# Attention pair-edge schedule: order of the q/k transposes, sample softmax, probability transposes, maxima and weighting between head pairs

A Trainium2 kernel in raw Bass, reviewed for correctness before it was run.

## The reference

~~~python
import jax, jax.numpy as jnp
from jax import lax
import numpy as np
D_MODEL = 1024
BATCH = 1
SEQ = 1024
DEPTH = 1
DEC_BATCH = 1
DEC_SEQ = 64
PAST_LEN = 2048
CHUNK = 64
D_RNN = 1024
N_RNN_HEADS = 16
RNN_BLOCK = D_RNN // N_RNN_HEADS
CONV_W = 4
LRU_C = 8.0
N_HEADS = 16
HEAD_DIM = 64
D_ATTN = N_HEADS * HEAD_DIM
Q_BLOCK = 128
N_GROUPS = 4
EXPERTS_PER_GROUP = 8
N_EXPERTS = N_GROUPS * EXPERTS_PER_GROUP
TOP_K = 2
D_EXPERT = 512
MOE_BLOCK = 128
EPS = 1e-6
NEG_INF = -1e30
D_IN = 2 * D_RNN + 3 * D_ATTN + N_HEADS + 2 * D_MODEL
SPLIT_POINTS = (D_RNN, 2 * D_RNN, 2 * D_RNN + D_ATTN, 2 * D_RNN + 2 * D_ATTN, 2 * D_RNN + 3 * D_ATTN,
                2 * D_RNN + 3 * D_ATTN + N_HEADS, 2 * D_RNN + 3 * D_ATTN + N_HEADS + D_MODEL)
kernel_name = "hawk_fox_hier_moe_stream_step"
def _rmsnorm(x, g):
    xf = x.astype(jnp.float32)
    y = xf * lax.rsqrt(jnp.mean(xf * xf, axis=-1, keepdims=True) + EPS)
    return (y * g.astype(jnp.float32)).astype(x.dtype)
def _lru_combine(left, right):
    a1, b1 = left
    a2, b2 = right
    return a1 * a2, a2 * b1 + b2
def _rg_lru(u, h0, w_a, b_a, w_x, b_x, lru_lambda):
    B, T, _ = u.shape
    ub = u.reshape(B, T, N_RNN_HEADS, RNN_BLOCK)
    r = jax.nn.sigmoid((jnp.einsum('bthi,hij->bthj', ub, w_a).reshape(B, T, D_RNN) + b_a).astype(jnp.float32))
    i = jax.nn.sigmoid((jnp.einsum('bthi,hij->bthj', ub, w_x).reshape(B, T, D_RNN) + b_x).astype(jnp.float32))
    log_a = -LRU_C * r * jax.nn.softplus(-lru_lambda.astype(jnp.float32))
    a = jnp.exp(log_a)
    b = jnp.sqrt(-jnp.expm1(2.0 * log_a)) * (i * u.astype(jnp.float32))
    b = b.at[:, 0].add(a[:, 0] * h0.astype(jnp.float32))
    _, h = lax.associative_scan(_lru_combine, (a, b), axis=1)
    return h, h[:, -1]
def _fox_attention(q, k, v, c_q, c_k, past):
    B, T, H, DH = q.shape
    qb = min(Q_BLOCK, T)
    nb = T // qb
    k_pos = jnp.arange(k.shape[1])
    ckT = c_k.transpose(0, 2, 1)[:, :, None, :]
    scale = HEAD_DIM ** -0.5
    def block(args):
        q_blk, cq_blk, q_pos = args
        s = jnp.einsum('bqhd,bkhd->bhqk', q_blk, k).astype(jnp.float32) * scale
        s = s + cq_blk.astype(jnp.float32).transpose(0, 2, 1)[..., None] - ckT
        s = jnp.where(k_pos[None, :] <= q_pos[:, None], s, NEG_INF)
        p = jax.nn.softmax(s, axis=-1)
        return jnp.einsum('bhqk,bkhd->bqhd', p.astype(v.dtype), v)
    q_r = q.reshape(B, nb, qb, H, DH).transpose(1, 0, 2, 3, 4)
    cq_r = c_q.reshape(B, nb, qb, H).transpose(1, 0, 2, 3)
    pos_r = (past + jnp.arange(T)).reshape(nb, qb)
    out = lax.map(block, (q_r, cq_r, pos_r))
    return out.transpose(1, 0, 2, 3, 4).reshape(B, T, H, DH)
def _grouped_experts(xf, eid, gate, w_gate_e, w_up_e, w_down_e):
    N, D = xf.shape
    A = N * TOP_K
    flat_e = eid.reshape(-1)
    order = jnp.argsort(flat_e)
    se = flat_e[order]
    tok = (order // TOP_K).astype(jnp.int32)
    counts = jnp.bincount(flat_e, length=N_EXPERTS)
    padded = (counts + MOE_BLOCK - 1) // MOE_BLOCK * MOE_BLOCK
    start = jnp.cumsum(counts) - counts
    pend = jnp.cumsum(padded)
    pstart = pend - padded
    dest = pstart[se] + jnp.arange(A) - start[se]
    nblk = (A + MOE_BLOCK - 1) // MOE_BLOCK + N_EXPERTS
    R = nblk * MOE_BLOCK
    row_tok = jnp.full((R,), N, jnp.int32).at[dest].set(tok)
    row_gate = jnp.zeros((R,), xf.dtype).at[dest].set(gate.reshape(-1)[order].astype(xf.dtype))
    blk_e = jnp.minimum(jnp.searchsorted(pend, jnp.arange(nblk) * MOE_BLOCK, side='right'), N_EXPERTS - 1)
    xpad = jnp.concatenate([xf, jnp.zeros((1, D), xf.dtype)], axis=0)
    xb = xpad[row_tok].reshape(nblk, MOE_BLOCK, D)
    def expert_block(args):
        xblk, e = args
        hdn = jax.nn.silu(xblk @ w_gate_e[e]) * (xblk @ w_up_e[e])
        return hdn @ w_down_e[e]
    yb = lax.map(expert_block, (xb, blk_e)).reshape(R, D)
    y = jnp.zeros((N + 1, D), xf.dtype).at[row_tok].add(yb * row_gate[:, None])
    return y[:N]
def _hier_moe(h, w_route_group, b_route_group, w_route_expert, b_route_expert, w_gate_e, w_up_e, w_down_e):
    B, T, D = h.shape
    xf = h.reshape(-1, D)
    N = xf.shape[0]
    g_logits = (xf @ w_route_group).astype(jnp.float32) + b_route_group.astype(jnp.float32)
    g_prob = jax.nn.softmax(g_logits, axis=-1)
    grp = jnp.argmax(g_logits, axis=-1)
    g_w = jnp.take_along_axis(g_prob, grp[:, None], axis=1)
    e_logits = ((xf @ w_route_expert).astype(jnp.float32) + b_route_expert.astype(jnp.float32)).reshape(N, N_GROUPS, EXPERTS_PER_GROUP)
    e_in = jnp.take_along_axis(e_logits, grp[:, None, None], axis=1)[:, 0]
    top_v, top_i = lax.top_k(e_in, TOP_K)
    gate = jax.nn.softmax(top_v, axis=-1) * g_w
    eid = grp[:, None] * EXPERTS_PER_GROUP + top_i
    return _grouped_experts(xf, eid, gate, w_gate_e, w_up_e, w_down_e).reshape(B, T, D)
def _layer(x, conv_hist, h0, k_hist, v_hist, lf_hist,
           norm1_g, w_in, conv_w, conv_b, w_a, b_a, w_x, b_x, lru_lambda, b_f, q_norm_g, k_norm_g,
           w_rnn_out, w_attn_out, w_o, norm2_g, w_route_group, b_route_group, w_route_expert, b_route_expert,
           w_gate_e, w_up_e, w_down_e):
    B, T, _ = x.shape
    P = k_hist.shape[1]
    xn = _rmsnorm(x, norm1_g)
    z = xn @ w_in
    u_x, u_g, q, k, v, f_logit, g_rnn, g_attn = jnp.split(z, SPLIT_POINTS, axis=-1)
    conv_in = jnp.concatenate([conv_hist.astype(u_x.dtype), u_x], axis=1)
    conv_out = lax.conv_general_dilated(conv_in, conv_w.astype(u_x.dtype)[:, None, :], (1,), 'VALID',
                                        dimension_numbers=('NWC', 'WIO', 'NWC'),
                                        feature_group_count=D_RNN) + conv_b
    new_conv = conv_in[:, -(CONV_W - 1):]
    h_seq, h_last = _rg_lru(conv_out, h0, w_a, b_a, w_x, b_x, lru_lambda)
    rnn_y = (jax.nn.gelu(u_g) * h_seq.astype(x.dtype)) @ w_rnn_out
    q = _rmsnorm(q.reshape(B, T, N_HEADS, HEAD_DIM), q_norm_g)
    k = _rmsnorm(k.reshape(B, T, N_HEADS, HEAD_DIM), k_norm_g)
    v = v.reshape(B, T, N_HEADS, HEAD_DIM)
    lf = jax.nn.log_sigmoid(f_logit.astype(jnp.float32) + b_f.astype(jnp.float32))
    k_all = jnp.concatenate([k_hist.astype(k.dtype), k], axis=1)
    v_all = jnp.concatenate([v_hist.astype(v.dtype), v], axis=1)
    c_all = jnp.cumsum(jnp.concatenate([lf_hist.astype(jnp.float32), lf], axis=1), axis=1)
    attn = _fox_attention(q, k_all, v_all, c_all[:, P:], c_all, P)
    attn_y = attn.reshape(B, T, D_ATTN) @ w_attn_out
    x = x + (jax.nn.sigmoid(g_rnn) * rnn_y + jax.nn.sigmoid(g_attn) * attn_y) @ w_o
    x = x + _hier_moe(_rmsnorm(x, norm2_g), w_route_group, b_route_group, w_route_expert, b_route_expert,
                      w_gate_e, w_up_e, w_down_e)
    return x, new_conv, h_last, k, v, lf
def setup_inputs(seed: int = 0) -> dict:
    key = jax.random.key(seed)
    ks = jax.random.split(key, 32)
    n = jax.random.normal
    L = DEPTH
    u = jax.random.uniform(ks[14], (L, D_RNN), minval=0.9, maxval=0.999)
    a0 = u ** (1.0 / LRU_C)
    return {
        "x_prompt": n(ks[0], (BATCH, SEQ, D_MODEL), jnp.float32),
        "x_sample": n(ks[1], (DEC_BATCH, DEC_SEQ, D_MODEL), jnp.float32),
        "cache_k": n(ks[2], (L, DEC_BATCH, PAST_LEN, N_HEADS, HEAD_DIM), jnp.float32),
        "cache_v": n(ks[3], (L, DEC_BATCH, PAST_LEN, N_HEADS, HEAD_DIM), jnp.float32),
        "cache_logf": jax.nn.log_sigmoid(3.0 + n(ks[4], (L, DEC_BATCH, PAST_LEN, N_HEADS), jnp.float32)),
        "state_conv": n(ks[5], (L, DEC_BATCH, CONV_W - 1, D_RNN), jnp.float32),
        "state_rglru": 0.5 * n(ks[6], (L, DEC_BATCH, D_RNN), jnp.float32),
        "norm1_g": 1.0 + 0.05 * n(ks[7], (L, D_MODEL), jnp.float32),
        "w_in": n(ks[8], (L, D_MODEL, D_IN), jnp.float32) * D_MODEL ** -0.5,
        "conv_w": n(ks[9], (L, CONV_W, D_RNN), jnp.float32) * CONV_W ** -0.5,
        "conv_b": 0.01 * n(ks[10], (L, D_RNN), jnp.float32),
        "w_a": n(ks[11], (L, N_RNN_HEADS, RNN_BLOCK, RNN_BLOCK), jnp.float32) * RNN_BLOCK ** -0.5,
        "b_a": 0.01 * n(ks[12], (L, D_RNN), jnp.float32),
        "w_x": n(ks[13], (L, N_RNN_HEADS, RNN_BLOCK, RNN_BLOCK), jnp.float32) * RNN_BLOCK ** -0.5,
        "b_x": 0.01 * n(ks[15], (L, D_RNN), jnp.float32),
        "lru_lambda": jnp.log(a0) - jnp.log1p(-a0),
        "b_f": 3.0 + 0.1 * n(ks[16], (L, N_HEADS), jnp.float32),
        "q_norm_g": 1.0 + 0.05 * n(ks[17], (L, HEAD_DIM), jnp.float32),
        "k_norm_g": 1.0 + 0.05 * n(ks[18], (L, HEAD_DIM), jnp.float32),
        "w_rnn_out": n(ks[19], (L, D_RNN, D_MODEL), jnp.float32) * D_RNN ** -0.5,
        "w_attn_out": n(ks[20], (L, D_ATTN, D_MODEL), jnp.float32) * D_ATTN ** -0.5,
        "w_o": n(ks[21], (L, D_MODEL, D_MODEL), jnp.float32) * D_MODEL ** -0.5,
        "norm2_g": 1.0 + 0.05 * n(ks[22], (L, D_MODEL), jnp.float32),
        "w_route_group": n(ks[23], (L, D_MODEL, N_GROUPS), jnp.float32) * D_MODEL ** -0.5,
        "b_route_group": 0.01 * n(ks[24], (L, N_GROUPS), jnp.float32),
        "w_route_expert": n(ks[25], (L, D_MODEL, N_EXPERTS), jnp.float32) * D_MODEL ** -0.5,
        "b_route_expert": 0.01 * n(ks[26], (L, N_EXPERTS), jnp.float32),
        "w_gate_e": n(ks[27], (L, N_EXPERTS, D_MODEL, D_EXPERT), jnp.float32) * D_MODEL ** -0.5,
        "w_up_e": n(ks[28], (L, N_EXPERTS, D_MODEL, D_EXPERT), jnp.float32) * D_MODEL ** -0.5,
        "w_down_e": n(ks[29], (L, N_EXPERTS, D_EXPERT, D_MODEL), jnp.float32) * D_EXPERT ** -0.5,
    }
def reference(x_prompt, x_sample, cache_k, cache_v, cache_logf, state_conv, state_rglru,
              norm1_g, w_in, conv_w, conv_b, w_a, b_a, w_x, b_x, lru_lambda, b_f, q_norm_g, k_norm_g,
              w_rnn_out, w_attn_out, w_o, norm2_g, w_route_group, b_route_group, w_route_expert, b_route_expert,
              w_gate_e, w_up_e, w_down_e):
    Bp = x_prompt.shape[0]
    yp, ys = x_prompt, x_sample
    kp, vp, lfp, cvp, hp = [], [], [], [], []
    kss, vss, lfs, cvs, hs = [], [], [], [], []
    for l in range(DEPTH):
        lp = (norm1_g[l], w_in[l], conv_w[l], conv_b[l], w_a[l], b_a[l], w_x[l], b_x[l], lru_lambda[l], b_f[l],
              q_norm_g[l], k_norm_g[l], w_rnn_out[l], w_attn_out[l], w_o[l], norm2_g[l],
              w_route_group[l], b_route_group[l], w_route_expert[l], b_route_expert[l],
              w_gate_e[l], w_up_e[l], w_down_e[l])
        yp, c1, h1, k1, v1, f1 = _layer(
            yp, jnp.zeros((Bp, CONV_W - 1, D_RNN), yp.dtype), jnp.zeros((Bp, D_RNN), jnp.float32),
            jnp.zeros((Bp, 0, N_HEADS, HEAD_DIM), yp.dtype), jnp.zeros((Bp, 0, N_HEADS, HEAD_DIM), yp.dtype),
            jnp.zeros((Bp, 0, N_HEADS), jnp.float32), *lp)
        ys, c2, h2, k2, v2, f2 = _layer(
            ys, state_conv[l], state_rglru[l], cache_k[l], cache_v[l], cache_logf[l], *lp)
        kp.append(k1); vp.append(v1); lfp.append(f1); cvp.append(c1); hp.append(h1)
        kss.append(k2); vss.append(v2); lfs.append(f2); cvs.append(c2); hs.append(h2)
    return (yp, ys,
            jnp.stack(kp), jnp.stack(vp), jnp.stack(lfp), jnp.stack(cvp), jnp.stack(hp),
            jnp.stack(kss), jnp.stack(vss), jnp.stack(lfs), jnp.stack(cvs), jnp.stack(hs))
_drawn_inputs = setup_inputs
def setup_inputs(seed=0):
    import zlib
    import numpy as np
    out = dict(_drawn_inputs(seed))
    spreads = {}
    factors = {'cache_logf': 3.377,
     'b_a': 8.0,
     'b_x': 8.0,
     'q_norm_g': 2.942,
     'b_route_expert': 4.407,
     'b_route_group': 7.313}
    for name, (base, spread) in spreads.items():
        noise = np.random.default_rng([zlib.crc32(name.encode()), seed]).standard_normal(out[name].shape)
        drawn = base * np.exp(spread * noise) if base else spread * noise
        out[name] = __import__('jax').numpy.asarray(drawn.astype(out[name].dtype))
    for name, factor in factors.items():
        out[name] = (out[name] * factor).astype(out[name].dtype)
    return out
~~~

## The kernel before

This version passed the check below.

Parts that the change does not touch are left out, as marked.

~~~python
import concourse.bass as bass
from concourse import mybir
from contextlib import ExitStack
F32 = mybir.dt.float32
F32R = mybir.dt.float32r
BF16 = mybir.dt.bfloat16
I32 = mybir.dt.int32
U32 = mybir.dt.uint32
ALU = mybir.AluOpType
ACT = mybir.ActivationFunctionType
X_AXIS = mybir.AxisListType.X
P = 128
D = 1024
KT = D // P
T_PROMPT, T_SAMPLE, PAST = 1024, 64, 2048
T_ALL = T_PROMPT + T_SAMPLE
PT = T_PROMPT // P
NT = PT + 1
T_PAD = NT * P
CHUNKS = ((0, 512), (512, 512), (1024, T_SAMPLE))
BANK = 512
N_THIRDS, THIRD = 3, 364
T_WIDE = N_THIRDS * THIRD
CONV_W = 4
LRU_C = 8.0
HEADS, HD = 16, 64
PAIRS = HEADS // 2
PAST_TILES = PAST // P
KV_SAMPLE = PAST + T_SAMPLE
GROUPS, PER_GROUP = 4, 8
EXPERTS = GROUPS * PER_GROUP
F_EXP = 512
FT = F_EXP // P
TOP_K = 2
CAP = 96
OVER_MAX = TOP_K * T_ALL // CAP
BLOCKS_MAX = (EXPERTS + OVER_MAX + 1) // 2 * 2
SLOTS = BLOCKS_MAX * CAP
EPS = 1e-6
NEG = -1e30
QKV = 3 * P
COL_X, COL_G, COL_Q, COL_K, COL_V = 0, D, 2 * D, 3 * D, 4 * D
COL_F = 5 * D
COL_GATE_RNN = COL_F + HEADS
COL_GATE_ATTN = COL_GATE_RNN + D
V_NORM1, V_CONV, V_CONVB, V_BA, V_BX, V_LAM, V_H0, V_HIST = 0, 1, 5, 6, 7, 8, 9, 10
N_VEC = 13
# ... lines 48 to 79 left out
def normalize(nc, g):
    with ExitStack() as ctx:
        sb = lambda name, shape, dt=F32: ctx.enter_context(nc.sbuf_tensor(name, shape, dt))
# ... lines 83 to 90 left out
        turned = ctx.enter_context(nc.psum_tensor("turned", [P, 2, KT, P], F32))
        vec_ps = ctx.enter_context(nc.psum_tensor("vec_ps", [P, P], F32))
# ... lines 93 to 192 left out
def forget_gates(nc, g):
    with ExitStack() as ctx:
        sb = lambda name, shape, dt=F32: ctx.enter_context(nc.sbuf_tensor(name, shape, dt))
# ... lines 196 to 204 left out
        f_ps = ctx.enter_context(nc.psum_tensor("f_ps", [P, BANK], F32))
        new_ps = ctx.enter_context(nc.psum_tensor("new_ps", [HEADS, 3 * BANK], F32))
        past_ps = ctx.enter_context(nc.psum_tensor("past_ps", [HEADS, PAST], F32))
# ... lines 208 to 213 left out
        F = NT * HEADS
# ... lines 215 to 305 left out
def recurrent(nc, g):
    GATE_UNITS = 2 * len(CHUNKS)
    X_CLEARS, Y_CLEARS = 6, 3
    X_ROWS, Y_ROWS = (SLOTS + CAP) // (KT * X_CLEARS), (SLOTS - EXPERTS * CAP) // (KT * Y_CLEARS)
    assert X_ROWS <= P and Y_ROWS <= P
    assert X_ROWS * X_CLEARS * KT == SLOTS + CAP and Y_ROWS * Y_CLEARS * KT == SLOTS - EXPERTS * CAP
    with ExitStack() as ctx:
        sb = lambda name, shape, dt=F32: ctx.enter_context(nc.sbuf_tensor(name, shape, dt))
# ... lines 314 to 319 left out
        H = CONV_W - 1
# ... lines 321 to 326 left out
        ux_ps = ctx.enter_context(nc.psum_tensor("ux_ps", [P, N_THIRDS, BANK], F32))
        ug_ps = ctx.enter_context(nc.psum_tensor("ug_ps", [P, N_THIRDS, BANK], F32))
        gate_ps = ctx.enter_context(nc.psum_tensor("gate_ps", [P, 2, BANK], F32))
# ... lines 330 to 339 left out
        V_STEPS, A_STEPS = 19, 15
        with nc.Block() as block:
# ... lines 342 to 375 left out
            def _(pool):
                nc.gpsimd.memset(zrows[:, :], 0.0).then_inc(zrows_ready, 1)
                pool.wait_ge(zrows_ready, 1)
                with pool.Fori(0, KT) as c:
                    pool.wait_ge(ux_ready, c + 1)
                    alone(pool, g)
                    for table, start, rows, n in ((g.slot_x, 0, X_ROWS, X_CLEARS), (g.slot_y, EXPERTS * CAP, Y_ROWS, Y_CLEARS)):
                        for j in range(n):
                            pool.dma_start(table[bass.ds(c * (n * rows) + (start + j * rows), rows), :], zrows[0:rows, :])\
                                .then_inc(g.slots_cleared, 16)
                    pool.wait_ge(step_done, c + 2)
# ... lines 387 to 392 left out
            def _(pe):
# ... lines 394 to 401 left out
                with pe.Fori(0, KT) as c:
# ... lines 403 to 410 left out
                    for m in range(GATE_UNITS):
                        c0, n = CHUNKS[m % 3]
                        pe.wait_ge(gate_taken, c * GATE_UNITS + max(m - 1, 0) + 1)
                        last = nc.tensor.matmul(gate_ps[:, m % 2, 0:n], bd[:, m // 3, :], u_sb[:, c0:c0 + n],
                                                start=True, stop=True)
# ... lines 416 to 526 left out
def project(nc, g, sems, call, branch, w_out, gate_col, add, tag):
    with ExitStack() as ctx:
        sb = lambda name, shape, dt=F32: ctx.enter_context(nc.sbuf_tensor(tag + name, shape, dt))
# ... lines 530 to 534 left out
        gate_ps = ctx.enter_context(nc.psum_tensor(tag + "_gate_ps", [P, N_THIRDS, BANK], F32))
        proj_ps = ctx.enter_context(nc.psum_tensor(tag + "_proj_ps", [P, N_THIRDS, BANK], F32))
# ... lines 537 to 539 left out
        V_BEFORE = call * KT
        thirds = lambda ap: ap.rearrange("p (j t) -> p j t", t=THIRD)
        w_out_k = w_out[0].rearrange("(k p) n -> p k n", p=P)
        with nc.Block() as block:
# ... lines 544 to 605 left out
                for k in range(KT):
                    if k == 2:
                        round_p(0)
                    act.wait_ge(b_loaded[k % 2], 16 * (before // 2 + k // 2 + 1))
                    nc.scalar.copy(b_parts[0][:, k, :], b_raw[k % 2][:, :]).then_inc(b_rounded, 1)
                with act.Fori(0, KT - 1) as c:
                    step(c, True)
                step(KT - 1, False)
            @block.vector
            def _(dve):
                v = nc.vector
                def rest_g(c):
                    dve.wait_ge(g_rounded, before + c + 1)
                    v.tensor_tensor(wg_split[1][:, :, :], w_raw[:, :, :], wg_split[0][:, :, :], ALU.subtract).then_inc(g_split, 1)
                def rest_p(c):
                    dve.wait_ge(p_rounded, before + c + 1)
                    v.tensor_tensor(wp_split[1][:, :, :], w_raw[:, :, :], wp_split[0][:, :, :], ALU.subtract).then_inc(p_split, 1)
                V_STEPS = 2 if add else 1
                def step(c, more):
                    chain = Chain(dve, chain_v, V_BEFORE + c * V_STEPS)
                    if more:
                        rest_g(c + 1)
                    dve.wait_ge(proj_ready, before + c + 1)
                    dve.wait_ge(sig_ready, before + c + 2)
                    m = g.mT[:, bass.ds(c, 1), 0:T_WIDE].rearrange("p o t -> p (o t)")
                    if add:
                        chain(v.tensor_tensor(thirds(sig[:, :]), thirds(sig[:, :]), proj_ps[:, :, 0:THIRD], ALU.mult))
                        chain(v.tensor_tensor(m, m, sig[:, :], ALU.add), proj_taken)
                    else:
                        chain(v.tensor_tensor(thirds(m), thirds(sig[:, :]), proj_ps[:, :, 0:THIRD], ALU.mult), proj_taken)
                    chain.ended(V_STEPS)
                    if more:
                        rest_p(c + 1)
                rest_g(0)
                for k in range(KT):
                    if k == 2:
                        rest_p(0)
                    dve.wait_ge(b_rounded, before + k + 1)
                    v.tensor_tensor(b_parts[1][:, k, :], b_raw[k % 2][:, :], b_parts[0][:, k, :], ALU.subtract).then_inc(b_split, 1)
                with dve.Fori(0, KT - 1) as c:
                    step(c, True)
                step(KT - 1, False)
def attend(nc, g):
    UNITS = [(0, 0), (0, 1), (1, 0), (1, 1)]
    STEPS = [(u, j) for u in range(4) for j in range(4 * (UNITS[u][1] + 1))]
    NS = len(STEPS)
    last_step = lambda u: max(s for s in range(NS) if STEPS[s][0] == u)
    MAXES = [(u, t, c0) for u in range(4) for t in range(4 * UNITS[u][1], 4 * UNITS[u][1] + 4) for c0 in range(0, (t + 1) * P, BANK)]
    NM = len(MAXES)
    first_max = lambda u: min(n for n in range(NM) if MAXES[n][0] == u)
    end_max = lambda u: max(n for n in range(NM) if MAXES[n][0] == u) + 1
    U0_MAXES = end_max(0)
    HALVES = 2 * NT
    MAX_AT = {0: (4, 5, 6, 7), 1: (8, 9, 10, 11), 5: (12,), 6: (13,), 7: (14,), 8: (15,),
              9: (16, 17), 10: (18, 19), 11: (20, 21), 12: (22, 23)}
    ROWS_AT = {2: 1, 9: 2, 13: 3}
    PAST_GROUPS = PAST_TILES // 4
    PAST_AT = {18: 0, 19: 1, 20: 2, 21: 3}
    W_AT = {18: (0, 1), 22: (2,)}
    ROOT_AT, NORM_AT = 19, {20: 0, 21: 1, 22: 2}
    NORM_PARTS = 3
    BATCHES = NT // 2 + 1
    P_GROUPS = [list(range(j, j + 4)) for j in range(0, PAST_TILES, 4)] + [[PAST_TILES]]
    NP = len(P_GROUPS)
    EDGE = (("qk", 0), ("qk", 1), ("p", 0), ("max", 0), ("qk", 2), ("weigh", 0), ("max", 1), ("p", 1), ("qk", 3),
            ("weigh", 1), ("max", 2), ("p", 2), ("weigh", 2), ("max", 3), ("qk", 4), ("p", 3), ("rows", 0), ("weigh", 3),
            ("p", 4), ("weigh", 4))
    EDGE_LAST = tuple(e for q in range(NP) for e in (("p", q), ("weigh", q)))
    def turns_of(edge):
        order = []
        for s in range(NS):
            order += [("rows", ROWS_AT[s])] if s in ROWS_AT else []
            order += [("past", PAST_AT[s])] if s in PAST_AT else []
        order += [e for e in edge if e[0] in ("qk", "p", "rows")] + [("o", 0)]
        return {use: m for m, use in enumerate(order)}
    TURNS, TURNS_LAST = turns_of(EDGE), turns_of(EDGE_LAST)
    USES = len(TURNS)
    FIRST_USES = BATCHES + 1
    in_bank = lambda m, b: (m + 1 - b) // 2
    turned_count = lambda i, m: FIRST_USES + i * USES + m + 1
    taken_before = lambda i, m: in_bank(FIRST_USES, m % 2) + i * in_bank(USES, m % 2) + m // 2
    with ExitStack() as ctx:
        sb = lambda name, shape, dt=F32: ctx.enter_context(nc.sbuf_tensor(name, shape, dt))
        w_raw, w_parts = g.w_raw, g.w_parts
        out_T = sb("out_T", [P, T_WIDE])
        gain = sb("qk_gain", [P, 4, HD])
        qk_sb = sb("qk_sb", [P, NT, 4, HD])
        v_next, v_s = sb("v_next", [P, NT, P]), sb("v_s", [T_SAMPLE, P])
        v_one = sb("v_one", [P, PT, 2, P])
        squares = sb("qk_squares", [P, 2, 4, HD])
        rstd = sb("qk_rstd", [P, NT, 4])
        high = sb("qk_high", [P, 2, 2, T_PROMPT], F32R)
        cross = sb("qk_cross", [P, 2, 2, T_PROMPT], F32R)
        qk_s = sb("qk_s", [HD + 1, 4, T_SAMPLE])
        extra = sb("extra", [P, 4 * 4, 4])
        part = sb("neg_part", [P, NM])
        recip = sb("recip", [P, BANK])
        spare = g.mT[:, :, :].rearrange("p k t -> p (k t)")
        kT_past = spare[0:HD + 1, 0:2 * PAST].rearrange("p (h t) -> p h t", h=2)
        k_past, v_past = (spare[:, 2 * PAST + n * PAST:3 * PAST + n * PAST].rearrange("p (t d) -> p t d", d=P) for n in range(2))
        probs_s = spare[:, 2 * PAST:3 * PAST]
        probsT = [spare[:, 4 * PAST + b * BANK:4 * PAST + (b + 1) * BANK] for b in range(2)]
        probs_tail = sb("probs_tail", [P, T_SAMPLE])
        warm = sb("warm", [P, 1])
        neg_max, total = sb("neg_max", [P, 3]), sb("exp_total", [P, 2])
        o_s = recip[:, 0:P]
        scores = ctx.enter_context(nc.psum_tensor("scores", [P, 4 * BANK], F32))
        out_b = ctx.enter_context(nc.psum_tensor("out_ps", [P, BANK], F32))
        turn_ps = ctx.enter_context(nc.psum_tensor("turn_ps", [P, 2, BANK], F32))
        proj_ps = ctx.enter_context(nc.psum_tensor("proj_ps", [P, BANK], F32))
        max_ps = scores[:, 0:BANK]
        st_ps = [scores[:, (1 + b) * BANK:(2 + b) * BANK] for b in range(2)]
        out_ps = [scores[:, 3 * BANK:4 * BANK], out_b[:, :]]
        tail = proj_ps[:, 0:T_SAMPLE]
        rows_of = lambda h: slice(h * HD, (h + 1) * HD)
        span_of = lambda s: (max(UNITS[STEPS[s][0]][1] * BANK, STEPS[s][1] * P), (UNITS[STEPS[s][0]][1] + 1) * BANK)
        sem = lambda name: g.sem("a_" + name)
        gain_loaded, past_k_loaded, past_v_loaded, c_loaded = sem("gain_loaded"), sem("k_loaded"), sem("v_loaded"), sem("c_loaded")
        cs_loaded, kv_ready, kv_stored, v_copied, vs_copied = sem("cs_loaded"), sem("kv_ready"), sem("kv_stored"), sem("v_copied"), sem("vs_copied")
        w_loaded, w_rounded, w_split = g.w_loaded, g.w_rounded, g.w_split
        pair_done, pair_stored = sem("pair_done"), sem("pair_stored")
        qkv_ready, tile_taken, sq_summed = sem("qkv_ready"), sem("tile_taken"), sem("sq_summed")
        mean_ready, rstd_ready = sem("mean_ready"), sem("rstd_ready")
        turned = sem("turned")
        turn_taken = [sem(f"turn_taken{b}") for b in range(2)]
        high_ready, cross_ready, copy_ready, ones_ready = sem("high_ready"), sem("cross_ready"), sem("copy_ready"), sem("ones_ready")
        max_scored, max_taken, rows_asked, rows_ready = sem("max_scored"), sem("max_taken"), sem("rows_asked"), sem("rows_ready")
        st_ready, exp_ready, pv_done, out_taken = sem("st_ready"), sem("exp_ready"), sem("pv_done"), sem("out_taken")
        half_ready, scores_ready, max_ready, soft_ready, sample_done = (sem("half_ready"), sem("scores_ready"), sem("max_ready"),
                                                                       sem("soft_ready"), sem("sample_done"))
        chain_v, chain_a, chain_g = sem("chain_v"), sem("chain_a"), sem("chain_g")
        with nc.Block() as block:
# ... lines 738 to 848 left out
            def _(pe):
# ... lines 850 to 897 left out
                def step(i, ahead):
# ... lines 899 to 904 left out
                    def score(s):
# ... lines 906 to 927 left out
                        last.then_inc(st_ready, 1)
                    def weigh(s):
                        u, j = STEPS[s]
                        h, c = UNITS[u]
# ... lines 932 to 1001 left out
                    for s in range(NS):
# ... lines 1003 to 1026 left out
                        if s in ROWS_AT:
                            u = ROWS_AT[s]
                            bank = bank_of("rows", u)
                            pe.wait_ge(rows_asked, i * 4 + u + 1)
                            alone(pe, g)
                            turn_rows(u, bank)
                        if s in PAST_AT:
                            turn_past(PAST_AT[s])
                        weigh(s)
                        some_max()
                    score_stream()
                    if ahead:
                        pe.wait_ge(kv_ready, i + 2)
                        alone(pe, g)
                    for what, n in EDGE if ahead else EDGE_LAST:
                        if what == "qk":
                            bank = bank_of("qk", n)
                            turn_qk(n, bank)
                        elif what == "p":
                            turn_probs(n)
                        elif what == "weigh":
                            weigh_probs(n)
                        elif what == "max":
                            if n == 0:
                                pe.wait_ge(high_ready, i * BATCHES + BATCHES + 2)
# ... lines 1052 to 1057 left out
                        else:
                            bank = bank_of("rows", 0)
                            pe.wait_ge(rows_asked, i * 4 + 5)
                            alone(pe, g)
# ... lines 1062 to 1070 left out
            def _(act):
                sc = nc.scalar
                def take_tile(p, t, acc, first=False):
# ... lines 1074 to 1078 left out
                    if not first or t >= 2:
                        act.wait_ge(sq_summed, p * NT + max(t - 1, 0))
                        alone(act, g)
                    sc.activation(squares[:, t % 2, :, :], q_and_k, ACT.Square).then_inc(tile_taken, 1)
# ... lines 1083 to 1132 left out
                round_w(1, 2)
                def step(i, ahead, more):
                    use = TURNS if ahead else TURNS_LAST
                    def exp(s):
                        q0, q1 = span_of(s)
                        act.wait_ge(st_ready, i * NS + s + 1)
                        alone(act, g)
                        if s >= 2:
                            act.wait_ge(pv_done, i * NS + s - 1)
                            alone(act, g)
                        sc.activation(probsT[s % 2][:, 0:q1 - q0], st_ps[s % 2][:, 0:q1 - q0], ACT.Exp).then_inc(exp_ready, 1)
                    def rows(u, p):
                        m = use["rows", u]
                        act.wait_ge(turned, turned_count(i, m))
                        alone(act, g)
                        take_rows(u, m % 2)
                        act.wait_ge(rows_ready, p * 4 + u + 1)
                        alone(act, g)
                        act.sem_inc(turn_taken[m % 2], 1)
                    def past(c):
                        m = use["past", c]
                        act.wait_ge(turned, turned_count(i, m))
                        alone(act, g)
                        for h in range(2):
                            last = sc.copy(kT_past[0:HD, h, c * BANK:(c + 1) * BANK], turn_ps[rows_of(h), m % 2, :])
                            if h == 0:
                                last.then_inc(chain_a, 1)
                        last.then_inc(turn_taken[m % 2], 1)
                    exp(0)
                    for s in range(NS):
                        if s + 1 < NS:
                            exp(s + 1)
                        if ahead and s == 0:
                            act.wait_ge(kv_stored, i * 64 + 64)
                            alone(act, g)
                            act.wait_ge(v_copied, i * 2 + 2)
                            alone(act, g)
                            act.wait_ge(vs_copied, i + 1)
                            alone(act, g)
                        if ahead and s < HALVES and s % 2:
                            take_tile(i + 1, s // 2, proj_ps)
                        if s in ROWS_AT:
                            rows(ROWS_AT[s], i)
                        if s in PAST_AT:
                            past(PAST_AT[s])
                        if ahead and s == ROOT_AT:
                            root(i + 1)
                            sc.activation(warm[:, :], g.ident[:, 0:1], ACT.Exp).then_inc(chain_a, 1)
                        if more and s in W_AT:
                            for n in W_AT[s]:
                                round_w(i + 2, n)
                    def soft_stream():
                        act.wait_ge(max_ready, i + 1)
                        alone(act, g)
                        sc.activation(probs_s, scores[:, :], ACT.Exp, bias=neg_max[:, 0:1], accum_out=total[:, 0:1]).then_inc(chain_a, 1)
                        sc.activation(probs_tail[:, :], tail, ACT.Exp, bias=neg_max[:, 0:1], accum_out=total[:, 1:2]).then_inc(soft_ready, 1)
                    if not ahead:
                        soft_stream()
                        return
                    for b in range(BATCHES):
                        m = use["qk", b]
                        act.wait_ge(turned, turned_count(i, m))
                        alone(act, g)
                        take_qk(b, m % 2)
                        if b == 1:
                            soft_stream()
                    rows(0, i + 1)
                with act.Fori(0, PAIRS - 2) as i:
                    step(i, True, True)
                step(PAIRS - 2, True, False)
                step(PAIRS - 1, False, False)
            @block.vector
            def _(dve):
                v = nc.vector
                edge = Chain(dve, chain_g)
                edge(v.memset(out_T[:, T_ALL:T_WIDE], 0.0))
                edge(v.memset(extra[:, :, :], 1.0))
                edge(v.memset(qk_s[HD:HD + 1, 0:2, :], 1.0))
                dve.sem_inc(pair_stored, 16)
                dve.wait_ge(gain_loaded, 64)
                edge(v.tensor_scalar(gain[:, 0:2, :], gain[:, 0:2, :], HD ** -0.5, None, ALU.mult))
                def sum_squares(chain, p, t):
                    dve.wait_ge(tile_taken, 3 * (p * NT + t + 1))
                    alone(dve, g)
                    chain(v.reduce_sum(rstd[:, t, :], squares[:, t % 2, :, :], axis=X_AXIS), sq_summed)
                def mean(chain):
                    chain(v.tensor_scalar(rstd[:, :, :], rstd[:, :, :], 1.0 / HD, EPS, ALU.mult, ALU.add))
                    chain(v.reciprocal(rstd[:, :, :], rstd[:, :, :]), mean_ready)
                def norm_part(chain, p, s):
                    if s == 0:
                        dve.wait_ge(rstd_ready, p + 1)
                        alone(dve, g)
                    n = NT // NORM_PARTS
                    span = qk_sb[:, s * n:(s + 1) * n, :, :]
                    chain(v.tensor_tensor(span, span, rstd[:, s * n:(s + 1) * n, :].unsqueeze(3).to_broadcast([P, n, 4, HD]), ALU.mult))
                    chain(v.tensor_tensor(span, span, gain[:, :, :].unsqueeze(1).to_broadcast([P, n, 4, HD]), ALU.mult),
                          kv_ready if s == NORM_PARTS - 1 else None)
                def take_cross(chain, p, b, bank):
                    dve.wait_ge(high_ready, p * BATCHES + b + 1)
                    alone(dve, g)
                    if b == BATCHES - 1:
                        dve.sem_inc(turn_taken[bank], 1)
                        return
                    cols = slice(2 * b * P, (2 * b + 2) * P)
                    for h in range(2):
                        by_z = turn_ps[rows_of(h), bank, :].rearrange("p (n z c) -> p z n c", n=2, z=2)
                        for z in range(2):
                            into = slice(HD, P) if z == 0 else slice(0, HD)
                            halves = lambda ap: ap.rearrange("p (n c) -> p n c", n=2)
                            chain(v.tensor_tensor(halves(cross[into, h, z, cols]), by_z[:, z, :, :], halves(high[0:HD, h, z, cols]),
                                                  ALU.subtract), turn_taken[bank] if h and z else None)
                    dve.sem_inc(cross_ready, 1)
                def maximum(chain, p, n):
                    u, t, c0 = MAXES[n]
                    w = min(BANK, (t + 1) * P - c0)
                    dve.wait_ge(max_scored, p * NM + n + 1)
                    alone(dve, g)
                    c = UNITS[u][1]
                    out = part[:, n:n + 1] if c else extra[:, u * 4 + t, 2:3]
                    chain(v.tensor_reduce(out, max_ps[:, 0:w], X_AXIS, ALU.max, negate=True), max_taken)
                    if n == end_max(u) - 1:
                        if c:
                            halves = part[:, first_max(u):end_max(u)].rearrange("p (t b) -> p t b", b=2)
                            chain(v.tensor_tensor(extra[:, u * 4:(u + 1) * 4, 2], halves[:, :, 0], halves[:, :, 1], ALU.min))
                        dve.sem_inc(rows_asked, 1)
                V_BATCH = 4 * (BATCHES - 1)
                V_FIRST = NT + 2 + 2 * NORM_PARTS + V_BATCH + U0_MAXES
                V_STEPS = V_FIRST + (NM - U0_MAXES) + 2 + 4 * 2 + 4 + NP + 3 + 2
                chain = Chain(dve, chain_v)
                for t in range(NT):
# ... lines 1263 to 1271 left out
                def step(i, ahead):
# ... lines 1273 to 1284 left out
                    def take_probs(q):
# ... lines 1286 to 1288 left out
                        if q >= 2:
                            dve.wait_ge(sample_done, i * NP + q - 1)
                            alone(dve, g)
                        rows = T_SAMPLE if q == NP - 1 else P
                        n = len(P_GROUPS[q]) * P
                        chain(v.tensor_copy(probsT[q % 2][0:rows, 0:n], turn_ps[0:rows, m % 2, 0:n]), turn_taken[m % 2])
                    for s in range(NS):
                        for n in MAX_AT.get(s, ()):
# ... lines 1297 to 1306 left out
                    alone(dve, g)
                    chain(v.tensor_reduce(neg_max[:, 0:1], scores[:, 0:2 * BANK], X_AXIS, ALU.max, negate=True))
                    dve.wait_ge(scores_ready, i + 1)
                    alone(dve, g)
                    chain(v.tensor_reduce(neg_max[:, 1:2], scores[:, 2 * BANK:4 * BANK], X_AXIS, ALU.max, negate=True))
                    chain(v.tensor_reduce(neg_max[:, 2:3], tail, X_AXIS, ALU.max, negate=True))
                    chain(v.tensor_reduce(neg_max[:, 0:1], neg_max[:, 0:3], X_AXIS, ALU.min), max_ready)
                    for what, n in EDGE if ahead else EDGE_LAST:
                        if what == "qk":
                            take_cross(chain, i + 1, n, use["qk", n] % 2)
                        if what == "p":
                            if n == 0:
                                take_out(3)
                            take_probs(n)
                        if what == "max":
                            maximum(chain, i + 1, n)
                    chain(v.tensor_tensor(total[:, 0:1], total[:, 0:1], total[:, 1:2], ALU.add))
# ... lines 1324 to 1339 left out
def merge(nc, g, w, x1, xn2, logits):
    R = GROUPS + EXPERTS
    with ExitStack() as ctx:
        sb = lambda name, shape, dt=F32: ctx.enter_context(nc.sbuf_tensor("m_" + name, shape, dt))
# ... lines 1344 to 1348 left out
        prod = ctx.enter_context(nc.psum_tensor("m_prod", [P, 2, D], F32))
        turn_ps = ctx.enter_context(nc.psum_tensor("m_turn", [P, KT, P], F32))
        logit_ps = ctx.enter_context(nc.psum_tensor("m_logits", [P, NT, R], F32))
# ... lines 1352 to 1355 left out
        turned, turn_taken, logits_ready, chain_v, chain_a, tail_clear = (sem("turned"), sem("turn_taken"), sem("logits_ready"),
                                                                          sem("chain_v"), sem("chain_a"), sem("tail_clear"))
        rows = lambda t: T_SAMPLE if t == PT else P
        with nc.Block() as block:
            @block.sync
# ... lines 1361 to 1375 left out
            def _(pe):
# ... lines 1377 to 1391 left out
                for t in range(NT + 2):
                    if t < NT:
                        if t >= 2:
                            pe.wait_ge(x1_ready, t - 1)
                        for c in range(D // BANK):
                            for k in range(KT):
                                if t == 0 and k == 0:
                                    pe.wait_ge(w_loaded[c], 16)
                                last = te.matmul(prod[0:rows(t), t % 2, c * BANK:(c + 1) * BANK], g.mT[:, k, t * P:t * P + rows(t)],
                                                 w_o[:, k, c * BANK:(c + 1) * BANK], start=(k == 0), stop=(k == KT - 1))
                        last.then_inc(prod_ready, 1)
# ... lines 1403 to 1426 left out
            def _(dve):
# ... lines 1428 to 1431 left out
                for t in range(NT):
                    dve.wait_ge(prod_ready, t + 1)
                    n = rows(t)
                    chain(v.tensor_tensor(x1[0:n, t, :], x1[0:n, t, :], prod[0:n, t % 2, :], ALU.add), x1_ready)
                    dve.wait_ge(sq_ready, t + 1)
# ... lines 1437 to 1443 left out
def route(nc, g, w, xn2, logits, gates, slots, passes, expert_of):
    OVER = BLOCKS_MAX - EXPERTS
    with ExitStack() as ctx:
        sb = lambda name, shape, dt=F32: ctx.enter_context(nc.sbuf_tensor("q_" + name, shape, dt))
# ... lines 1448 to 1469 left out
        counts_ps = ctx.enter_context(nc.psum_tensor("q_counts", [P, 2, BANK], F32))
# ... lines 1471 to 1474 left out
        W = NT * EXPERTS
        with nc.Block() as block:
# ... lines 1477 to 1506 left out
            def _(dve):
# ... lines 1508 to 1516 left out
                def first_of(out, values, top, down, n, scratch):
                    chain(tt(out, values, top.unsqueeze(2).to_broadcast([P, NT, n]), ALU.is_equal))
                    chain(tt(out, out, down.unsqueeze(1).to_broadcast([P, NT, n]), ALU.mult))
                    chain(v.tensor_reduce(scratch, out, X_AXIS, ALU.max))
                    chain(tt(out, out, scratch.unsqueeze(2).to_broadcast([P, NT, n]), ALU.is_equal))
                by_group = logits[:, :, 0:GROUPS]
                chain(v.tensor_reduce(s1[:, :], by_group, X_AXIS, ALU.max))
                chain(tt(wide4[:, :, :], by_group, s1[:, :].unsqueeze(2).to_broadcast([P, NT, GROUPS]), ALU.subtract), exp_asked)
                first_of(grp[:, :, :], by_group, s1[:, :], down4[:, :], GROUPS, s2[:, :])
# ... lines 1526 to 1530 left out
                chain(v.reduce_sum(inner[:, :, :], spread[:, :, :, :], axis=X_AXIS))
                chain(v.tensor_reduce(s1[:, :], inner[:, :, :], X_AXIS, ALU.max))
                first_of(pick[0][:, :, :], inner[:, :, :], s1[:, :], down8[:, :], PER_GROUP, s2[:, :])
                chain(v.scalar_tensor_tensor(wide8[:, :, :], pick[0][:, :, :], NEG, inner[:, :, :], ALU.mult, ALU.add))
                chain(v.tensor_reduce(s3[:, :], wide8[:, :, :], X_AXIS, ALU.max))
                first_of(pick[1][:, :, :], wide8[:, :, :], s3[:, :], down8[:, :], PER_GROUP, s2[:, :])
                chain(tt(s3[:, :], s3[:, :], s1[:, :], ALU.subtract), exp_asked)
# ... lines 1538 to 1590 left out
PIECES, PIECE, RING = 6, 2048, 3
class ExpertWeights:
    def __init__(self, nc, g, ctx):
        self.raw = [ctx.enter_context(nc.sbuf_tensor(f"e_raw{c}", [P, PIECE], F32)) for c in range(PIECES)]
# ... lines 1595 to 1603 left out
def experts(nc, g, w, passes, expert_of):
    with ExitStack() as ctx:
        sb = lambda name, shape, dt=F32: ctx.enter_context(nc.sbuf_tensor("e_" + name, shape, dt))
# ... lines 1607 to 1612 left out
        xT_ps = ctx.enter_context(nc.psum_tensor("e_xT_ps", [P, 2, BANK], F32))
        hT_ps = ctx.enter_context(nc.psum_tensor("e_hT_ps", [P, BANK], F32))
        gate_ps = ctx.enter_context(nc.psum_tensor("e_gate_ps", [CAP, F_EXP], F32))
        up_ps = ctx.enter_context(nc.psum_tensor("e_up_ps", [CAP, F_EXP], F32))
        y_ps = ctx.enter_context(nc.psum_tensor("e_y_ps", [CAP, D], F32))
# ... lines 1618 to 1829 left out
def combine(nc, g, x1, gates, slots):
    BUFS = 3
    with ExitStack() as ctx:
        got = [[ctx.enter_context(nc.sbuf_tensor(f"c_got{s}_{b}", [P, D], F32)) for b in range(BUFS)] for s in range(TOP_K)]
        sem = lambda name: g.sem("c_" + name)
        gathered = [sem(f"gathered{b}") for b in range(BUFS)]
        summed, chain_v, y_stored = sem("summed"), sem("chain_v"), sem("y_stored")
        rows = lambda t: T_SAMPLE if t == PT else P
        with nc.Block() as block:
            @block.gpsimd
            def _(pool):
                for t in range(NT):
                    if t >= BUFS:
                        pool.wait_ge(summed, t - BUFS + 1)
                    for s in range(TOP_K):
                        pool.indirect_dma_start(out=got[s][t % BUFS][0:rows(t), :], out_offset=None, in_=g.slot_y[:, :],
                                                in_offset=bass.IndirectOffsetOnAxis(ap=slots[0:rows(t), s, t:t + 1], axis=0))\
                            .then_inc(gathered[t % BUFS], 16)
            @block.vector
            def _(dve):
                chain = Chain(dve, chain_v)
                for t in range(NT):
                    n = rows(t)
                    dve.wait_ge(gathered[t % BUFS], 16 * TOP_K * (t // BUFS + 1))
                    for s in range(TOP_K):
# ... lines 1855 to 1857 left out
            def _(sp):
                for t in range(NT):
                    sp.wait_ge(summed, t + 1)
                    out = g.out_y_s[0] if t == PT else g.out_y_p[0, t * P:(t + 1) * P, :]
                    sp.dma_start(out, x1[0:rows(t), t, :]).then_inc(y_stored, 16)
                sp.wait_ge(y_stored, 16 * NT)
def back(nc, g, mixed):
    with ExitStack() as ctx:
        sb = lambda name, shape, dt=F32: ctx.enter_context(nc.sbuf_tensor(name, shape, dt))
# ... lines 1867 to 1869 left out
        with ExitStack() as weights:
            w = ExpertWeights(nc, g, weights)
            with nc.sbuf_tensor("xn2", [P, NT, D], F32) as xn2, nc.sbuf_tensor("logits", [P, NT, GROUPS + EXPERTS], F32) as logits:
# ... lines 1873 to 1877 left out
_INS = ["x_prompt", "x_sample", "cache_k", "cache_v", "cache_logf", "state_conv", "state_rglru", "norm1_g", "w_in",
# ... lines 1879 to 1881 left out
_OUTS = [("out_y_p", (1, T_PROMPT, D)), ("out_y_s", (1, T_SAMPLE, D)),
# ... lines 1883 to 1888 left out
def layer(nc, ctx, a):
# ... lines 1890 to 1896 left out
    sb = lambda name, shape, dt=F32: ctx.enter_context(nc.sbuf_tensor(name, shape, dt))
    g.sem = lambda name: ctx.enter_context(nc.semaphore(name))
    g.early, early = [], ExitStack()
    def early_sem(name):
        g.early.append(early.enter_context(nc.semaphore(name)))
# ... lines 1902 to 1906 left out
    g.slot_x = nc.dram_tensor("slot_x", [SLOTS + CAP, D], F32, kind="Internal").ap()
    g.slot_y = nc.dram_tensor("slot_y", [SLOTS, D], F32, kind="Internal").ap()
    g.neg_c_new = nc.dram_tensor("neg_c_new", [HEADS, T_SAMPLE], F32, kind="Internal").ap()
    g.c_rows = nc.dram_tensor("c_rows", [HEADS, 3, T_PROMPT], F32R, kind="Internal").ap()
    g.neg_c_past = nc.dram_tensor("neg_c_past", [HEADS, PAST], F32, kind="Internal").ap()
# ... lines 1912 to 1917 left out
    g.mT = mixed.enter_context(nc.sbuf_tensor("mT", [P, KT, T_PAD], F32, side="right"))
    g.y_T = nc.dram_tensor("y_T", [KT, P, T_WIDE], F32, kind="Internal").ap()
    g.attn_T = nc.dram_tensor("attn_T", [KT, P, T_WIDE], F32, kind="Internal").ap()
    with ExitStack() as front:
        g.xh, g.xl = (front.enter_context(nc.sbuf_tensor(name, [P, KT, T_PAD], F32R)) for name in ("xh", "xl"))
        normalize(nc, g)
        with nc.sbuf_tensor("w_raw0", [P, KT, P], F32) as raw0, nc.sbuf_tensor("w_raw1", [P, KT, P], F32) as raw1, \
                nc.sbuf_tensor("w_qkv_hi", [P, KT, QKV], F32R) as hi, nc.sbuf_tensor("w_qkv_lo", [P, KT, QKV], F32R) as lo:
# ... lines 1926 to 1939 left out
def kernel(**inputs):
# ... lines 1941 to 1945 left out
    for name in _INS:
        arrays[name] = np.ascontiguousarray(inputs[name])
        aps[name] = nc.dram_tensor(name, arrays[name].shape, F32, kind="ExternalInput").ap()
    for name, shape in _OUTS:
        aps[name] = nc.dram_tensor(name, shape, F32, kind="ExternalOutput").ap()
# ... lines 1951 to 1955 left out
~~~

## The change

Between two head pairs, the tensor engine finishes the sample stream of pair i and prepares the q/k of pair i+1. The change runs all five q/k transpose batches back to back at the start of that edge. The sample softmax on the scalar engine then follows the last batch, instead of sitting between batches 1 and 2. The probability transposes, unit-0 maxima and weighting matmuls are interleaved afterwards, so that each engine has work while it waits for another.

~~~diff
--- before.py
+++ after.py
@@ -666,11 +666,10 @@
     NORM_PARTS = 3
     BATCHES = NT // 2 + 1
     P_GROUPS = [list(range(j, j + 4)) for j in range(0, PAST_TILES, 4)] + [[PAST_TILES]]
     NP = len(P_GROUPS)
-    EDGE = (("qk", 0), ("qk", 1), ("p", 0), ("max", 0), ("qk", 2), ("weigh", 0), ("max", 1), ("p", 1), ("qk", 3),
-            ("weigh", 1), ("max", 2), ("p", 2), ("weigh", 2), ("max", 3), ("qk", 4), ("p", 3), ("rows", 0), ("weigh", 3),
-            ("p", 4), ("weigh", 4))
+    EDGE = (("qk", 0), ("qk", 1), ("qk", 2), ("qk", 3), ("qk", 4), ("p", 0), ("max", 0), ("p", 1), ("weigh", 0), ("max", 1),
+            ("weigh", 1), ("max", 2), ("p", 2), ("max", 3), ("weigh", 2), ("p", 3), ("rows", 0), ("weigh", 3), ("p", 4), ("weigh", 4))
     EDGE_LAST = tuple(e for q in range(NP) for e in (("p", q), ("weigh", q)))
     def turns_of(edge):
         order = []
         for s in range(NS):
@@ -1193,10 +1192,9 @@
                         m = use["qk", b]
                         act.wait_ge(turned, turned_count(i, m))
                         alone(act, g)
                         take_qk(b, m % 2)
-                        if b == 1:
-                            soft_stream()
+                    soft_stream()
                     rows(0, i + 1)
                 with act.Fori(0, PAIRS - 2) as i:
                     step(i, True, True)
                 step(PAIRS - 2, True, False)
~~~

## The check

The check is the build for the chip, then a run in the instruction-level simulator with its race detector on. The run must end, and the outputs must be finite and agree with the reference within bounds. The ways it can end:

A. it passes
B. a data race: two accesses to the same memory (SBUF, PSUM or DRAM) that nothing orders, a PSUM bank conflict among them
C. a semaphore race: a wait that different increments can meet, or an increment or clear that is not ordered with a wait and can change what the wait sees
D. deadlock or hang: instructions wait on each other for ever, whether the build finds the cycle, the simulator stops, or the run times out
E. NaN or inf turns up in an output or on the way
F. wrong values: finite, but they differ from the reference by more than the check allows
G. a read of memory that was never written or still holds another tile's data, or an access out of bounds
H. the build refuses the kernel: no space, an operand or instruction that the hardware rules do not allow, or a check of the builder such as low-precision accumulation
I. the chip stops the program with an error

## The review, before the run

**Content of EDGE.** Old and new both have 20 entries: qk 0–4, p 0–4, weigh 0–4, max 0–3 and rows 0. `USES` stays 19. The number of DVE `chain` calls per trip is unchanged, so `V_STEPS` and `chain.ended` still fit.

**Turn numbers.** The steps use m = 0..6 (three rows, four past). The edge now gives qk0..4 = 7..11, p0..p3 = 12..15, rows0 = 16, p4 = 17 and o = 18. PE, ACT and DVE all read the same `use` table. The p turns used to be all odd, and now p0 to p3 alternate banks. The visible readers take `m % 2`, and `EDGE_LAST` already alternates.

**turn_taken counts.**
- p0 (bank 0) must wait for 3 + 10i + 6. Bank 0 has had m = 0,2,4,6,8,10, which is six.
- p1 (bank 1) must wait for 3 + 9i + 6. Bank 1 has had m = 1,3,5,7,9,11, the last being qk4.
- The qk4 release is `dve.sem_inc(turn_taken[bank], 1)` after the `high_ready` wait, so ACT has read the bank. The increment cannot overtake qk2's, because PE transposes qk4 only once qk2 is released.

**Deadlock walk.**
- qk2 needs qk0's bank, hence ACT `take_qk(0)` and DVE `take_cross(0)`. DVE reaches that after the four `neg_max` reductions, which need only `score_stream`. qk3 and qk4 follow the same pattern.
- ACT then enters `soft_stream`. Its `max_ready` was raised before the DVE edge loop, so no cycle forms.
- DVE order is p0, max0, p1, max1, max2, p2, max3, p3, p4, the same relative order as on PE.
- `take_probs(2)` waits for weigh0, p3 for weigh1 and p4 for weigh2. PE issues each of those weighs before the matching transpose.
- rows0 needs max3 through `rows_asked`. Both engines do max3 before p3, and rows0 comes after it.
- ACT ends with `rows(0, i + 1)` in both versions.

**Bank waits before reuse.** weigh0 precedes p2, weigh1 precedes p3, weigh2 precedes rows0 (m = 16), and weigh3 precedes p4. No bank is turned again before its weigh has been issued.

**Softmax against the max bank.** This deserves the least trust. `max_ps` is `scores[:, 0:BANK]`, which `soft_stream` reads, and the softmax now runs later. max0 still follows p0, and p0 cannot transpose `probs_s` until `soft_ready`. That wait lies in omitted lines, but p0 before max0 was also the old order. `tail` in `proj_ps` and the next pair's `st_ps` sit behind the same point.

**qk2–qk4 no longer behind the softmax.**
- `take_qk` and `take_cross` overwrite `high`, `cross` and, for batch 4, presumably `qk_s`. The last PE readers of pair i are the scores, the maxima (finished by step 12) and `score_stream`. All precede the edge on PE, and ACT waits for `turned`.
- `soft_stream` reads `scores`, `tail` and `neg_max`, none of which the q/k batches touch.
- `weigh_probs` should need only V and `probsT`.
- Back-to-back batches are what the prologue appears to do, since `FIRST_USES` is BATCHES + 1.

**PSUM conflicts.** ACT and DVE share a turn bank only in sequence, through `high_ready`. `take_out(3)` reads `out_b` while ACT may read `scores` and `proj_ps`, which are different banks. rows0 is in bank 0 while p3 and p4 are in bank 1.

**max inputs.** Unit 0 uses tiles 0–3, that is batches 0 and 1. The wait `i * BATCHES + BATCHES + 2` still covers them, and all five batches are now done by then.

**probsT and probs_s.** DVE writes `probsT[0]` only after p0's turn, which follows the last weigh of pair i. `probs_s` overlays `k_past`, whose transposes are finished by step 21.

**Last pair.** `EDGE_LAST` and its early `soft_stream()` return are untouched.

**Numerics and build.** The operations and the values they work on are the same; their order and some of their turn banks change. Nothing new is allocated.

What remains is omitted code, such as DMA queues or waits inside `turn_probs`, that might rely on the old interleave.

A 88%, B 4%, C 2%, D 3%, E 0.5%, F 1.5%, G 0.5%, H 0.4%, I 0.1%.

Forecast: A

## The result

The version passed the check. It also gave the right result on a Trainium2 chip.

## An earlier try

An earlier version of this change failed with a data race:

~~~text
PsumBankConflict: PSUM bank conflict (core 0): Activation READ(scores) and the earlier PE WRITE(scores) both use PSUM bank 0, partitions 0-31, and nothing orders them: the earlier instruction is PE instruction #820 and engine Activation is only synchronized with PE instructions through #818. Two engines may not access one 2048-byte PSUM bank within the same 32-partition quadrant at the same time, reads included and whether or not their bytes overlap (here partitions 0-127 on PE and 0-127 on Activation): the bank is one single-ported RAM per partition and the hardware does not arbitrate. On trn2 the NEFF runs to completion and NRT reports TRAINIUM_NC_ERROR_TYPE_PSUM_COLLISION (NRT_EXEC_COMPLETED_WITH_ERR, code 1004), a colliding read can return corrupted data and a colliding Activation or DVE write is mostly dropped; measured for every pairing of a PE write, an Activation read or write and a DVE read or write in one block, clean across quadrants and across banks. Order the two with a semaphore wait, or put them on different banks. (neuron-cc's scheduler fences such pairs, in a pass concourse does not run; Tile serializes the accesses to each PSUM bank.)
[cut]
~~~

From that version to this one:

~~~diff
--- before.py
+++ after.py
@@ -661,20 +661,20 @@
     ROWS_AT = {2: 1, 9: 2, 13: 3}
     PAST_GROUPS = PAST_TILES // 4
     PAST_AT = {18: 0, 19: 1, 20: 2, 21: 3}
     W_AT = {18: (0, 1), 22: (2,)}
     ROOT_AT, NORM_AT = 19, {20: 0, 21: 1, 22: 2}
     NORM_PARTS = 3
     BATCHES = NT // 2 + 1
     P_GROUPS = [list(range(j, j + 4)) for j in range(0, PAST_TILES, 4)] + [[PAST_TILES]]
     NP = len(P_GROUPS)
-    EDGE = (("qk", 0), ("qk", 1), ("qk", 2), ("qk", 3), ("qk", 4), ("max", 0), ("p", 0), ("max", 1), ("p", 1), ("weigh", 0),
-            ("max", 2), ("weigh", 1), ("max", 3), ("p", 2), ("rows", 0), ("weigh", 2), ("p", 3), ("weigh", 3), ("p", 4), ("weigh", 4))
+    EDGE = (("qk", 0), ("qk", 1), ("qk", 2), ("qk", 3), ("qk", 4), ("p", 0), ("max", 0), ("p", 1), ("weigh", 0), ("max", 1),
+            ("weigh", 1), ("max", 2), ("p", 2), ("max", 3), ("weigh", 2), ("p", 3), ("rows", 0), ("weigh", 3), ("p", 4), ("weigh", 4))
     EDGE_LAST = tuple(e for q in range(NP) for e in (("p", q), ("weigh", q)))
     def turns_of(edge):
         order = []
         for s in range(NS):
             order += [("rows", ROWS_AT[s])] if s in ROWS_AT else []
             order += [("past", PAST_AT[s])] if s in PAST_AT else []
         order += [e for e in edge if e[0] in ("qk", "p", "rows")] + [("o", 0)]
         return {use: m for m, use in enumerate(order)}
     TURNS, TURNS_LAST = turns_of(EDGE), turns_of(EDGE_LAST)
~~~

## Which parts matter

Each of these was run through the same check:

- the change without its part at lines 670 to 672 (from `EDGE = (("qk", 0), ("qk", 1), ("p", 0), ("max", 0), ("qk", 2), ("weigh`) of the kernel before: deadlocked ("DeadlockException: Deadlock detected! / simulate(): machine quiescent with 5 timeline(s) still parked — deadlock: /   core 0 I-1985: parked on SemWait { wait: SyncWait { sync_type: semaphore, id: 174, ant_name: Some("a_soft_ready"), wait_mode: sem_ge_reg, wait_value: None, wait_reg: Some("PE_tmp_1369") }, receive_overhead_ns: 12 }")
- the change without its part at lines 1197 to 1198 (from `if b == 1:`) of the kernel before: passed the check

## Why

The edge holds because the tensor engine's next writes into the score banks come after the sample softmax has finished reading them, and because no engine waits for something its partner does later in its own list.

**Softmax against maxima, on PSUM.** `soft_stream` reads `scores[:, :]`, all four banks, on the scalar engine. `max_ps = scores[:, 0:BANK]` is the first of those banks, and the tensor engine writes it for `("max", 0)`. In the new `EDGE`, `("p", 0)` stands before `("max", 0)`. The probability transposes wait for `soft_ready`, which `soft_stream` raises on its second activation. The wait itself is in a left-out line, but the deadlocked run shows the tensor engine parked on `a_soft_ready`.

The earlier try is the small slip. It had `("max", 0)` directly after `("qk", 4)` and before `("p", 0)`. The visible wait for that maximum is `pe.wait_ge(high_ready, i * BATCHES + BATCHES + 2)`, which covers q/k batches 0 and 1 and says nothing of the softmax. The detector reported "Activation READ(scores) and the earlier PE WRITE(scores) both use PSUM bank 0". The diff from that try to this version changes only `EDGE`, so the order of its entries decides it. That the reported write is the first maximum is an inference from the code.

**Softmax against transposes, as a cycle.** In the new order the tensor engine issues qk 0–4 and then p 0. The scalar engine takes qk 0–4 and then runs `soft_stream`. Each side's wait is met by something earlier in the other's list. `max_ready` comes from the vector engine before its edge loop.

With the old `EDGE` and the softmax after the loop, the tensor engine has p 0 before qk 2, while the scalar engine has the take of qk 2 before `soft_stream`. The tensor engine waits at p 0 for `soft_ready`. The scalar engine then waits on `turned` for qk 2, which comes later on the tensor engine. That run deadlocked. The tensor engine's park is in the message; the scalar engine's is read from the code.

**Which part is needed.** Leaving out the second part, so that `soft_stream()` stays at `if b == 1:`, passed. Moving the softmax is therefore not what makes the change correct; given the move, the old `EDGE` cannot stay.

**Turn banks.** `USES` is still 19 and `FIRST_USES` is 6. The edge turns are now qk 7–11, p0–p3 12–15, rows 16, p4 17 and o 18. For p0, `taken_before` gives 3 + 10i + 6, which matches the six earlier even turns. For p1 it gives 3 + 9i + 6, matching the odd ones. The visible consumers take the bank from the same table, as in `take_cross(chain, i + 1, n, use["qk", n] % 2)`. A bank parity fixed by hand would have broken when the p turns stopped being all odd (not run).

**probsT reuse.** `dve.wait_ge(sample_done, i * NP + q - 1)` makes the vector engine's copies of p2, p3 and p4 wait for weigh 0, 1 and 2. The tensor engine issues those before p2, p3 and p4 respectively, so no cycle arises.

**Maxima.** Both engines keep max 0, max 1, max 2, p 2, max 3, p 3 in that order, and rows 0 follows max 3, which raises `rows_asked`.

**Not settled.** The left-out bodies of `turn_probs`, `weigh_probs` and `score_stream` and the loads into `k_past` are vouched for only by the pass and the chip run. Whether the new order is faster is not shown.

## On a chip

This version also gave the right result on a Trainium2 chip, so for this run nothing is left open about values; timing was not shown. The Trainium skill's page "PSUM — Partial Sum Buffer" says colliding reads can return wrong data near the edge of the overlap window without any error, so the `soft_ready` order before `("max", 0)` is a stronger ground than one clean run.

## The review in hindsight

The forecast was right, and the deciding step was the paragraph "Softmax against the max bank". It saw that `max_ps` is a slice of what `soft_stream` reads, that the softmax now runs later, and that "max0 still follows p0, and p0 cannot transpose `probs_s` until `soft_ready`". The earlier try, which put max 0 before p 0, raced on that bank, so the place named as least trusted was the right one. The wait on `soft_ready` lay in left-out lines and was inferred; the deadlocked run confirms that the tensor engine does wait on it.

The walk "ACT then enters `soft_stream`. Its `max_ready` was raised before the DVE edge loop, so no cycle forms" was also sound. It did not state the condition it rests on, that all five qk turns stand before p 0 on the tensor engine, although the order it listed has that.

One loose line stands under "Bank waits before reuse": "No bank is turned again before its weigh has been issued". The order it states is true, but under that heading it suggests that the weighing frees the turn banks. After a probability transpose, the bank of `turn_ps` is freed by `turn_taken[m % 2]` on the `tensor_copy` in `take_probs`. The weighing gates reuse of `probsT` through `sample_done`. The conclusion is unaffected, since the turn counts were worked out separately.

## What to carry to other kernels

When a PSUM read is moved later, list every later access by another engine to each bank it covers, reads and slices under other names included, and find the wait that puts each one after the read. A wait on some other input of the writer need not do it: in the earlier try `high_ready` stood before the maximum and the bank still raced. When two engines walk a shared schedule, check each signal in both code orders, because moving the softmax on the scalar engine alone deadlocked until the tensor engine's order moved with it.
